# A change to a kernel

A Trainium2 kernel in raw Bass. Each change is traced through the code before it is run; then its result is given, and at the end why.

## The inputs

From the reference program:

~~~python
D_MODEL = 1024
BATCH = 1
SEQ = 512
DEPTH = 1
PLE_DIM = 256
HEAD_DIM = 64
D_CONF = 3 * D_MODEL // 8
D_SHORT = 3 * D_MODEL // 8
D_POOL = D_MODEL - D_CONF - D_SHORT
D_IN = 2 * D_CONF + 3 * D_SHORT + D_POOL
IN_SPLITS = tuple(int(v) for v in np.cumsum([D_CONF, D_CONF, D_SHORT, D_SHORT, D_SHORT]))
CONF_KERNEL = 31
SHORT_KERNEL = 3
POOL_WINDOWS = (2, 4, 8, 16)
N_POOL_GROUPS = len(POOL_WINDOWS)
POOL_GROUP = D_POOL // N_POOL_GROUPS
N_EXPERTS = 32
TOP_K = 4
D_EXPERT = D_MODEL
SWIGLU_LIMIT = 7.0
SWIGLU_ALPHA = 1.702
MOE_BLOCK = 128
LN_EPS = 1e-5
DEEPNORM_ALPHA = float((2 * DEPTH) ** 0.25)
DEEPNORM_BETA = float((8 * DEPTH) ** -0.25)
ATTN_WIDTH = D_MODEL // 2
ATTN_HEADS = 8
ATTN_HEAD_DIM = ATTN_WIDTH // ATTN_HEADS
DILATED_PAIRS = ((128, 1), (512, 4), (2048, 16))
ATTN_BLOCK = 128
ROPE_THETA = 10000.0
HGRN_WIDTH = D_MODEL - ATTN_WIDTH
HGRN_EXPAND = 128
HGRN_HEADS = HGRN_WIDTH // HGRN_EXPAND
HGRN_CHUNK = 16
NORM_EPS = 1e-6
def setup_inputs(seed=0):
    out = dict(first_inputs(seed))
    for name, value in second_inputs(seed + 1).items():
        if name != "x":
            out[name + "_2"] = value
    return out
def setup_inputs(seed=0):
    import zlib
    import numpy as np
    out = dict(_drawn_inputs(seed))
    spreads = {}
    factors = {'conv_a_b': 2.698,
     'ln_a_b': 3.908,
     'router_b': 2.71,
     'b_gate_up': 7.932,
     'b_down': 5.238,
     'norm1_w_2': 4.296,
     'hgrn_norm_w_2': 6.846,
     'norm2_w_2': 13.47,
     'final_norm_w_2': 7.444}
    for name, (base, spread) in spreads.items():
        noise = np.random.default_rng([zlib.crc32(name.encode()), seed]).standard_normal(out[name].shape)
        drawn = base * np.exp(spread * noise) if base else spread * noise
        out[name] = __import__('jax').numpy.asarray(drawn.astype(out[name].dtype))
    for name, factor in factors.items():
        out[name] = (out[name] * factor).astype(out[name].dtype)
    return out
~~~

## The kernel

This version passes the check below. Parts that the changes do not touch are left out, as marked.

~~~python
from contextlib import ExitStack
import numpy as np
import concourse.bass as bass
from concourse import mybir
ALU = mybir.AluOpType
ACT = mybir.ActivationFunctionType
AX = mybir.AxisListType
F32 = mybir.dt.float32
F32R = mybir.dt.float32r
I32 = mybir.dt.int32
U32 = mybir.dt.uint32
P = 128
S = 512
D = 1024
KT = D // P
TT = S // P
C_CONF = 384
NC_T = C_CONF // P
D_POOL = 256
CONV_A = 31
CONV_B = 3
POOL_PAD = 16
E = 32
TOPK = 4
ALPHA = float(2 ** 0.25)
LN_EPS = 1e-5
NORM_EPS = 1e-6
LIMIT = 7.0
SW_ALPHA = 1.702
CAP = 96
BLOCKS = (S * TOPK + E * (CAP - 1)) // CAP
TABLE = BLOCKS + 2
LEAST_BLOCKS = -(-S * TOPK // CAP)
MAX_PER_EXPERT = -(-S // CAP)
META = 64
NB_META = 56
META_T = META - 1
NO_ROW = 2 * TOPK * S
META_LAST = META - 2
GU_CHUNKS = 4
HALVES = 3 * GU_CHUNKS
RAW = 6
PAIRS = 4
HEADS = 8
DH = 64
SCALE = DH ** -0.5
HG_HEADS = 4
LEVELS = 9
AHEAD = 4
TILE_LEVELS = 7
FFN = 2816
FFN_T = FFN // P
NEG = -1.0e30
RING = 6
CH = 4096
HW = CH // 2
PRE = 10
PRE_SLOT = [0, 1, 2, 3, 4, 5, 3, 4, 5, 3]
RING2 = 3
POST = 9
FFN_HALVES = FFN_T + FFN_T // 2
FRAW = 3
FPAIRS = 3
PAR = {}
# ... lines 65 to 71 left out
N_PAR = _at
class Steps:
    def __init__(self, eng, sem, base=0):
        self.eng, self.sem, self.base, self.n = eng, sem, base, 0
    def __call__(self, ins):
        self.mark(ins)
        self.wait()
    def mark(self, ins):
        ins.then_inc(self.sem, 1)
        self.n += 1
    def wait(self):
        self.eng.wait_ge(self.sem, self.base + self.n)
def build(nc, a):
    ctx = ExitStack()
    with ctx:
        def sb(name, shape, dt=F32):
            return ctx.enter_context(nc.sbuf_tensor(name, shape, dt))
        def sem(name):
            return ctx.enter_context(nc.semaphore(name))
        with nc.sbuf_tensor("ring_r", [P, RING * CH], F32R) as ring_r, nc.sbuf_tensor("room_r", [P, 24576], F32R) as room_r:
            pass
        ring = sb("ring", [P, RING * CH])
        room = sb("room", [P, 24576])
# ... lines 95 to 105 left out
        bank = [ctx.enter_context(nc.psum_tensor(f"bank{i}", [P, 512], F32)) for i in range(8)]
        def v(at, n):
            return room[:, at:at + n]
        def vr(at, n):
            return room_r[:, at:at + n]
        def slot(n):
            return ring[:, n * CH:(n + 1) * CH]
        def pcol(name, n=0):
            return par[:, PAR[name] + n:PAR[name] + n + 1]
        eps_ln, eps_rms = pcol("eps", 0), pcol("eps", 1)
        ident = cst[:, 0:P]
        ones = cst[:, P:2 * P]
        before = cst[:, 2 * P:3 * P]
        xT = v(0, KT * S).rearrange("p (k t) -> p k t", k=KT)
        z = v(4096, 17 * S).rearrange("p (j t) -> p j t", j=17)
        UP = 544
        upad = v(12800, NC_T * UP).rearrange("p (i t) -> p i t", i=NC_T)
        cpad = v(14432, NC_T * 516).rearrange("p (i t) -> p i t", i=NC_T)
        PP = S + POOL_PAD
# ... lines 125 to 129 left out
        AV, AG, CG, BV, BG, PL = [0, 2, 4], [1, 3, 5], [6, 8, 10], [7, 9, 11], [14, 15, 16], [12, 13]
# ... lines 131 to 138 left out
        GT = v(9216, S)
# ... lines 140 to 161 left out
        diag_gate = v(14336, TT * TOPK * P).rearrange("p (c t) -> p c t", c=TT * TOPK)
        raw_w = [ring[:, n * HW:(n + 1) * HW] for n in range(RAW)]
        pair = [ring_r[:, n * CH:(n + 1) * CH] for n in (4, 5, 3)] + [vr(20480, CH)]
        w_hi = [q[:, 0:HW] for q in pair]
        w_lo = [q[:, HW:CH] for q in pair]
        yk = [t.rearrange("p (k d) -> p k d", k=TOPK) for t in (v(9216, CH), v(4096, CH), slot(4), slot(5))]
        idx_tok = sb("idx_tok", [P, 1], U32)
# ... lines 169 to 195 left out
        AT = ring[:, 4 * CH:6 * CH].rearrange("p (h j t) -> p h j t", h=HG_HEADS, j=TT)
# ... lines 197 to 208 left out
        u2T_hi = vr(0, KT * S).rearrange("p (k t) -> p k t", k=KT)
        u2T_lo = vr(20480, KT * S).rearrange("p (k t) -> p k t", k=KT)
        fraw_w = [ring[:, n * HW:(n + 1) * HW] for n in (0, 1, 6)]
        fpair = [ring_r[:, n * CH:(n + 1) * CH] for n in (5, 1, 2)]
        f_hi = [q[:, 0:HW] for q in fpair]
        f_lo = [q[:, HW:CH] for q in fpair]
        kt_hi, kt_lo = (ring_r[:, at:at + 4 * S].rearrange("p (k t) -> p k t", k=4) for at in (4 * CH, 4 * CH + HW))
        fact = v(4096, FFN_T * S).rearrange("p (f t) -> p f t", f=FFN_T)
        fsig = v(15360, 2 * S).rearrange("p (a t) -> p a t", a=2)
        outt = hn
        h_dram = nc.dram_tensor("h_rows", (S, D), F32).ap()
        y_dram = nc.dram_tensor("expert_rows", (TOPK * S, D), F32).ap()
        slot_dram = nc.dram_tensor("slot_rows", (TABLE * CAP, 2), U32).ap()
        names = """xT_in consts_in xtok_in start_in ln1_rows_in late_in table_zeroed h_out scattered y_out z_ready z_evac
            pads_ready conv_ready sq_ready mean_ready var_ready std_ready ln_a_ready sgl_ready pool_in_ready
            pool_ready pool_out_ready mixT_ready mix_ready mix_evac v1_ready s1_ready hn_ready hT_done_a
            hT_done_v hnT_ready h_ready router_ready mask_ready pos_ready e_ready ex_ready meta_ready dest_ready
            gm_ready gT_ready GT_ready pleg_ready plep_ready ple_parts ple_evac bdn_ready bdn_done idx_in
            idx_kept tok_kept rows_in bias_in bias_hi bias_split sel_ready hi_done lo_dve lo_pool half_used evac_done
            sig_done act_ready xt_ready x_hi x_lo turned act_hi act_lo y_copied diag_ready combined acc_done ln2_rows_in fin_row_in c2_in v2_ready s2_ready x2_ready ss_ready
            un_ready unT_ready uT_done_a uT_done_v p_ready p_evac hsig_ready rot_done fK_ready lv_ready lv_upd
            lv_copied asum_ready p_evac_v vt_ready vt_evac o_ready o_evac osq_ready oms_ready ostd_ready
            hmix_ready sc_ready sc_done e2_ready pn_ready pt_ready pt_evac pv_ready pv_evac o2_ready h3_ready
            ss3_ready un3_ready unT3_ready u2T_hi u2T_lo f_ready fs_ready f_evac fhi_done flo_done kt_hi kt_lo fd_ready h4_ready
            ss4_ready out_ready out_written pool_waited dve_steps act_steps pool_steps moe_dve lb_ready
            lbe_ready""".split()
        s = {n: sem(n) for n in names}
        chunk_in = [sem(f"chunk_in{n}") for n in range(RING)]
        raw_in = [sem(f"raw_in{n}") for n in range(RAW)]
        yk_in = [sem(f"yk_in{n}") for n in range(TT)]
        swap_in = [sem(f"swap_in{n}") for n in range(2)]
        pre_used = ([("z_ready", 4), ("z_ready", 8), ("z_ready", 12), ("z_ready", 16), ("z_ready", 17),
                     ("mix_ready", 7), ("mix_ready", 8), ("pleg_ready", 7), ("pleg_ready", 8), ("plep_ready", 8)])
        post_used = ([("p_ready", 4 * (c + 1)) for c in range(5)] + [("vt_ready", 4), ("vt_ready", 8)]
                     + [("o2_ready", 7), ("o2_ready", 8)])
        assert len(pre_used) == PRE and len(post_used) == POST
        def chunk_cols(n):
            return {4: KT * P, 9: 2 * D}.get(n, CH)
        def chunk(eng, n):
            q = PRE_SLOT[n]
            eng.wait_ge(chunk_in[q], 16 * PRE_SLOT[0:n + 1].count(q))
            return slot(q)
        def split_by_pool(i):
            return i % 4 == 3
        def split_count(b, i):
            if split_by_pool(i):
                return s["lo_pool"], b * (HALVES // 4) + (i // 4 + 1)
            return s["lo_dve"], b * (HALVES - HALVES // 4) + (i - i // 4 + 1)
        def chunk2(eng, n):
            q = n % RING2
            eng.wait_ge(chunk_in[q], 16 * (PRE_SLOT.count(q) + n // RING2 + 1))
            return slot(n % RING2)
        def xt_bank(b, q):
            return bank[6 + q] if isinstance(b, int) and b == 0 else bank[4 + q]
        def ffn_used(f):
            return 2 * f + 2 if f < FFN_T else 2 * FFN_T + (f - FFN_T) + 1
        block = ctx.enter_context(nc.Block())
        @block.sync
        def _(sp):
            sp.dma_start(xT[:, 0:KT // 2, :], a["xT"][:, 0:KT // 2 * S].rearrange("p (k t) -> p k t", k=KT // 2))\
              .then_inc(s["start_in"], 16)
            sp.dma_start(slot(0)[:, 0:CH // 2], a["wd"][0, :, 0:CH // 2]).then_inc(s["start_in"], 16)
            sp.dma_start(xT[:, KT // 2:KT, :], a["xT"][:, KT // 2 * S:KT * S].rearrange("p (k t) -> p k t", k=KT // 2))\
              .then_inc(s["xT_in"], 16)
            sp.dma_start(slot(0)[:, CH // 2:CH], a["wd"][0, :, CH // 2:CH]).then_inc(chunk_in[0], 16)
            for n in range(1, PRE):
# ... lines 275 to 277 left out
                if q in PRE_SLOT[0:n]:
                    name, count = pre_used[max(m for m in range(n) if PRE_SLOT[m] == q)]
                    sp.wait_ge(s[name], count)
                sp.dma_start(slot(q)[:, 0:chunk_cols(n)], a["wd"][n, :, 0:chunk_cols(n)]).then_inc(chunk_in[q], 16)
            sp.wait_ge(s["meta_ready"], 3)
            T = sp.value_load(meta[0:1, META_T:META_T + 1], min_val=LEAST_BLOCKS, max_val=BLOCKS)
            last = sp.value_load(meta[0:1, META_LAST:META_LAST + 1], min_val=LEAST_BLOCKS - 1, max_val=BLOCKS - 1)
            def block_loads(b, first):
                expert = sp.value_load(meta[0:1, bass.ts(b, 1)], min_val=0, max_val=E - 1)
                for i in range(HALVES):
                    if i >= RAW:
                        sp.wait_ge(*split_count(b, i - RAW))
                    elif not first:
                        sp.wait_ge(*split_count(b - 1, i + HALVES - RAW))
                    sp.dma_start(raw_w[i % RAW], a["wmoe"][bass.ts(expert, 1), i].rearrange("o p n -> (o p) n"))\
                      .then_inc(raw_in[i % RAW], 16)
            block_loads(0, True)
            sp.wait_ge(s["h_ready"], 2 * TT)
# ... lines 296 to 300 left out
            for n in range(POST):
                if n == 0:
                    sp.wait_ge(s["half_used"], last * HALVES + (RAW + 2))
                elif n >= RING2:
                    sp.wait_ge(s[post_used[n - RING2][0]], post_used[n - RING2][1])
# ... lines 306 to 328 left out
        def _(pool):
            step = Steps(pool, s["pool_steps"])
            places_row = places[0:CAP, :, :].rearrange("p n o -> p (n o)")
            step.mark(pool.memset(upad[:, :, 0:CONV_A - 1], 0.0))
            step.mark(pool.memset(cpad[:, :, 0:CONV_B - 1], 0.0))
            step.mark(pool.memset(ppad[:, :, 0:POOL_PAD], 0.0))
            pool.memset(pwin[:, :, 0:POOL_PAD], 0.0).then_inc(s["pads_ready"], 1)
            step.mark(pool.memset(places[:, :, 0:1], NO_ROW))
            step(pool.memset(places[:, :, 1:2], 0))
            pool.dma_start(slot_dram.rearrange("(p n) o -> p (n o)", p=CAP), places_row).then_inc(s["table_zeroed"], 16)
# ... lines 339 to 346 left out
            pool.wait_ge(s["hnT_ready"], KT)
            pool.dma_start(braw, a["bgu"]).then_inc(s["bias_in"], 16)
            pool.wait_ge(s["table_zeroed"], 16)
            pool.wait_ge(s["dest_ready"], 1)
# ... lines 351 to 354 left out
                                            pairs[:, 2 * c:2 * c + 2], None).then_inc(s["scattered"], 16)
            pool.wait_ge(s["scattered"], 16 * TT * TOPK)
            pool.dma_start(places_row, slot_dram.rearrange("(p n) o -> p (n o)", p=CAP)).then_inc(s["idx_in"], 16)
            pool.wait_ge(s["idx_in"], 16)
            pool.wait_ge(s["h_out"], 16 * TT)
            pool.wait_ge(s["meta_ready"], 3)
            T = pool.value_load(meta[0:1, META_T:META_T + 1], min_val=LEAST_BLOCKS, max_val=BLOCKS)
            def wait_counted(name, value):
                pool.wait_ge(s[name], value)
                pool.sem_inc(s["pool_waited"], 1)
            def gather(b):
                pool.tensor_copy(idx_tok[0:CAP, :], places[0:CAP, bass.ds(b, 1), 1]).then_inc(s["tok_kept"], 1)
                wait_counted("tok_kept", b + 1)
                pool.indirect_dma_start(xg[0:CAP, :], None, h_dram,
                                        bass.IndirectOffsetOnAxis(ap=idx_tok[0:CAP, :], axis=0))\
                    .then_inc(s["rows_in"], 16)
            def select(b):
                pool.tensor_copy(sel_cur, sel_all[:, bass.ds(b, 1)].broadcast_to([P, CAP])).then_inc(s["sel_ready"], 1)
            def split_lo(b, i):
                wait_counted("hi_done", b * HALVES + (i + 1))
                pool.tensor_tensor(w_lo[i % PAIRS], raw_w[i % RAW], w_hi[i % PAIRS].bitcast(F32), ALU.subtract)\
                    .then_inc(s["lo_pool"], 1)
            def rows_out(b):
                wait_counted("y_copied", b * 2 + 2)
                wait_counted("idx_kept", b + 1)
                pool.indirect_dma_start(y_dram, bass.IndirectOffsetOnAxis(ap=idx_row[0:CAP, :], axis=0),
                                        y_sb[0:CAP, :], None, bounds_check=TOPK * S - 1, oob_is_err=False)\
                    .then_inc(s["y_out"], 16)
            def block_pool(b, first):
                if not first:
                    rows_out(b - 1)
                split_lo(b, 3)
                wait_counted("rows_in", b * 16 + 16)
                wait_counted("xt_ready", b + 1)
                gather(b + 1)
                split_lo(b, 7)
                if not first:
                    wait_counted("y_out", b * 16)
                pool.tensor_copy(idx_row[0:CAP, :], places[0:CAP, bass.ds(b, 1), 0]).then_inc(s["idx_kept"], 1)
                wait_counted("half_used", b * HALVES + 2 * GU_CHUNKS)
                select(b + 1)
                split_lo(b, 11)
            gather(0)
            select(0)
            pool.wait_ge(s["ple_evac"], 2 * TT)
            pool.wait_ge(s["plep_ready"], 2 * TT)
            for c in range(TT * TOPK):
                i, k = divmod(c, TOPK)
                ins = pool.tensor_scalar(diag_gate[:, c, :], ident, gate[:, i, k:k + 1], None, ALU.mult)
            ins.then_inc(s["diag_ready"], 1)
            block_pool(0, True)
            with pool.Fori(1, BLOCKS + 1) as b:
                with pool.If(b <= T):
                    with pool.If(b < T):
                        block_pool(b, False)
                    with pool.If(b == T):
                        rows_out(b - 1)
        @block.scalar
        def _(act):
            step = Steps(act, s["act_steps"])
            act.dma_start(par[:, :], a["par"]).then_inc(s["consts_in"], 16)
            act.dma_start(cst[:, :], a["cst"]).then_inc(s["consts_in"], 16)
# ... lines 417 to 461 left out
            def split_hi(b, i, first=False):
                act.wait_ge(raw_in[i % RAW], b * (16 * HALVES // RAW) + 16 * (i // RAW + 1))
                if not first or i >= PAIRS:
                    act.wait_ge(s["half_used"], b * HALVES + (i - PAIRS + 1))
                act.activation(w_hi[i % PAIRS], raw_w[i % RAW], ACT.Copy).then_inc(s["hi_done"], 1)
            def gathered_hi(b):
                act.wait_ge(s["xt_ready"], b + 1)
                for q in range(2):
                    ins = act.activation(xT_hi[:, 4 * q:4 * q + 4, 0:CAP],
                                         xt_bank(b, q)[:, 0:4 * CAP].rearrange("p (k s) -> p k s", k=4), ACT.Copy)
                ins.then_inc(s["x_hi"], 1)
            def ple_gate(g):
                act.wait_ge(s["pleg_ready"], g + 1)
                if g >= 4:
                    act.wait_ge(s["ple_evac"], g - 3)
                act.activation(sgate[g % 4], bank[1 + g % 2][:, :], ACT.Sigmoid)
                act.wait_ge(s["plep_ready"], g + 1)
                act.activation(pproj[g % 4], bank[3 + g % 2][:, :], ACT.Copy).then_inc(s["ple_parts"], 1)
            act.wait_ge(s["h_ready"], 2 * TT)
            act.wait_ge(s["hnT_ready"], KT)
            for g in range(2 * TT):
                ple_gate(g)
                if g == 2 * TT - 2:
                    split_hi(0, 0, True)
                if g == 4:
                    act.wait_ge(s["gT_ready"], 1)
                    act.activation(GT[0:E, :], bank[6][0:E, :], ACT.Copy).then_inc(s["GT_ready"], 1)
                if g == 1:
                    act.wait_ge(s["bias_in"], 16)
                    act.activation(bias_tab, braw, ACT.Copy).then_inc(s["bias_hi"], 1)
            act.wait_ge(s["meta_ready"], 3)
            T = act.value_load(meta[0:1, META_T:META_T + 1], min_val=LEAST_BLOCKS, max_val=BLOCKS)
            def sigmoids(b, c):
                act.wait_ge(s["evac_done"], b * GU_CHUNKS + (c + 1))
                act.activation(sig_sb[0:CAP, c % 2, :], gu_sb[0:CAP, c % 2, 0:256], ACT.Sigmoid, scale=SW_ALPHA)\
                   .then_inc(s["sig_done"], 1)
            def turned_hi(b, c):
                act.wait_ge(s["turned"], b * GU_CHUNKS + (c + 1))
                act.activation(actT_hi[:, 2 * c:2 * c + 2, 0:CAP],
                               bank[2 + c % 2][:, 0:2 * CAP].rearrange("p (k s) -> p k s", k=2), ACT.Copy)\
                   .then_inc(s["act_hi"], 1)
            def outputs(b):
                act.wait_ge(s["half_used"], b * HALVES + HALVES)
                act.wait_ge(s["idx_kept"], b + 1)
                for n in range(2):
                    act.activation(y_sb[0:CAP, n * 512:(n + 1) * 512], bank[6 + n][0:CAP, :], ACT.Copy)\
                       .then_inc(s["y_copied"], 1)
            def first_part(b, first=False):
                for i in range(9):
                    split_hi(b, i + 3, first)
                    if i >= 2 and i % 2 == 0:
                        sigmoids(b, i // 2 - 1)
                    if i >= 4 and i % 2 == 0:
                        turned_hi(b, i // 2 - 2)
                gathered_hi(b + 1)
            act.wait_ge(s["plep_ready"], 2 * TT)
            gathered_hi(0)
            for i in range(1, 3):
                split_hi(0, i, True)
            act.wait_ge(s["bias_split"], 1)
            act.wait_ge(s["ple_evac"], 2 * TT)
            first_part(0, True)
            with act.Fori(1, BLOCKS + 1) as b:
                with act.If(b <= T):
                    with act.If(b < T):
                        split_hi(b, 0)
                        turned_hi(b - 1, GU_CHUNKS - 1)
                        split_hi(b, 1)
                        split_hi(b, 2)
                        outputs(b - 1)
                        first_part(b)
                    with act.If(b == T):
                        turned_hi(b - 1, GU_CHUNKS - 1)
                        outputs(b - 1)
            for i in range(TT):
# ... lines 537 to 583 left out
            def probs_out(h):
                act.wait_ge(s["pt_ready"], TT * (h + 1))
                if h >= 1:
                    act.wait_ge(s["pv_ready"], h)
                for j in range(TT):
                    ins = act.activation(pTa[:, j, j * P:S], bank[2 + j][:, j * P:S], ACT.Copy)
                ins.then_inc(s["pt_evac"], 1)
            def head_out(h):
                act.wait_ge(s["pv_ready"], h + 1)
                lo = (h % 2) * DH
                act.activation(mixed[lo:lo + DH, h // 2, :], bank[6 + h % 2][lo:lo + DH, :], ACT.Copy)\
                   .then_inc(s["pv_evac"], 1)
# ... lines 596 to 610 left out
            def ffn_hi(f):
                act.wait_ge(chunk_in[3 + f % FRAW], 16 * (PRE_SLOT.count(3 + f % FRAW) + f // FRAW + 1))
                if f >= FPAIRS:
                    act.wait_ge(s["f_ready"], ffn_used(f - FPAIRS))
                elif f >= 1:
                    act.wait_ge(s["o2_ready"], 2 * TT)
                act.activation(f_hi[f % FPAIRS], fraw_w[f % FRAW], ACT.Copy).then_inc(s["fhi_done"], 1)
            def tile_hi(k):
                act.wait_ge(s["f_evac"], k + 1)
                if k >= 4:
                    act.wait_ge(s["f_ready"], ffn_used(FFN_T + (k - 4) // 2))
                act.activation(kt_hi[:, k % 4, :], fact[:, k, :], ACT.Copy).then_inc(s["kt_hi"], 1)
# ... lines 623 to 654 left out
        def _(pe):
            def accumulate(out, pairs):
                n = len(pairs)
                for k, (lhsT, rhs) in enumerate(pairs):
                    ins = pe.matmul(out, lhsT, rhs, start=(k == 0), stop=(k == n - 1))
                return ins
            pe.wait_ge(s["start_in"], 32)
            w0 = slot(0).rearrange("p (k c) -> p k c", k=KT)
# ... lines 663 to 744 left out
            def gathered(b):
                pe.wait_ge(s["rows_in"], b * 16 + 16)
                for k in range(KT):
                    ins = pe.transpose(xt_bank(b, k // 4)[:, (k % 4) * CAP:(k % 4 + 1) * CAP],
                                       xg[0:CAP, k * P:(k + 1) * P], ident[0:CAP, 0:CAP])
                ins.then_inc(s["xt_ready"], 1)
# ... lines 751 to 756 left out
            T = pe.value_load(meta[0:1, META_T:META_T + 1], min_val=LEAST_BLOCKS, max_val=BLOCKS)
            pe.wait_ge(s["ple_parts"], 2 * TT)
            pe.wait_ge(s["bias_split"], 1)
            def product(out, x_hi, x_lo, w_hi, w_lo, start, stop):
                pe.matmul(out, x_hi, w_hi, start=start, stop=False, skip_group_check=True)
                pe.matmul(out, x_hi, w_lo, start=False, stop=False, skip_group_check=True)
                return pe.matmul(out, x_lo, w_hi, start=False, stop=stop, skip_group_check=True)
            def turn(b, c):
                pe.wait_ge(s["act_ready"], b * GU_CHUNKS + (c + 1))
                if c >= 2:
                    pe.wait_ge(s["act_lo"], b * GU_CHUNKS + (c - 1))
                for r in range(2):
                    ins = pe.transpose(bank[2 + c % 2][:, r * CAP:(r + 1) * CAP],
                                       act_sb[0:CAP, c % 2, r * P:(r + 1) * P], ident[0:CAP, 0:CAP])
                ins.then_inc(s["turned"], 1)
            def block_pe(b, first):
                pe.wait_ge(s["x_lo"], b + 1)
                pe.wait_ge(s["sel_ready"], b + 1)
                for i in range(2 * GU_CHUNKS):
                    c = i // 2
                    out = bank[c % 2][0:CAP, :]
                    if i % 2 == 0:
                        if not first or c >= 2:
                            pe.wait_ge(s["evac_done"], b * GU_CHUNKS + (c - 1))
                        pe.matmul(out, sel_cur, bias_tab[:, c * 512:(c + 1) * 512], start=True, stop=False,
                                  skip_group_check=True)
                    pe.wait_ge(*split_count(b, i))
                    hi, lo = (w[i % PAIRS].rearrange("p (k c) -> p k c", k=4) for w in (w_hi, w_lo))
                    for q in range(4):
                        k = 4 * (i % 2) + q
                        ins = product(out, xT_hi[:, k, 0:CAP], xT_lo[:, k, 0:CAP], hi[:, q, :], lo[:, q, :],
                                      False, k == KT - 1)
                    ins.then_inc(s["half_used"], 1)
                    if first:
                        if i >= 2:
# ... lines 792 to 798 left out
                for d in range(GU_CHUNKS):
# ... lines 800 to 802 left out
                    elif d == 0:
                        pe.wait_ge(s["y_copied"], b * 2)
                    pe.wait_ge(s["act_lo"], b * GU_CHUNKS + (d + 1))
                    pe.wait_ge(*split_count(b, i))
                    hi, lo = (w[i % PAIRS].rearrange("p (r c) -> p r c", r=2) for w in (w_hi, w_lo))
                    for r in range(2):
                        k = 2 * d + r
                        for n in range(2):
                            ins = product(bank[6 + n][0:CAP, :], actT_hi[:, k, 0:CAP], actT_lo[:, k, 0:CAP],
                                          hi[:, r, n * 512:(n + 1) * 512], lo[:, r, n * 512:(n + 1) * 512],
                                          k == 0, k == KT - 1)
                    ins.then_inc(s["half_used"], 1)
                    if d == 1:
                        turn(b, GU_CHUNKS - 1)
# ... lines 817 to 820 left out
            pe.wait_ge(s["x_lo"], T + 1)
            pe.wait_ge(s["act_lo"], T * GU_CHUNKS)
            pe.wait_ge(s["y_copied"], T * 2)
            pe.wait_ge(s["diag_ready"], 1)
# ... lines 825 to 895 left out
            def hgrn_out(h):
                if h >= 2:
                    pe.wait_ge(s["osq_ready"], h - 1)
                for j in range(TT):
                    ins = pe.matmul(bank[2 + h % 2][:, j * P:S], i_tok[:, j, h * P:(h + 1) * P], AT[:, h, j, j * P:S],
                                    start=(j == 0), stop=(j == TT - 1), skip_group_check=True)
                ins.then_inc(s["o_ready"], 1)
            def hgrn_ms(h):
                pe.wait_ge(s["osq_ready"], h + 1)
                if h >= 2:
                    pe.wait_ge(s["ostd_ready"], h - 1)
                accumulate(bank[4 + h % 2][:, :], [(ones, osq[:, h % 2, :])]).then_inc(s["oms_ready"], 1)
# ... lines 908 to 914 left out
            def scores(u):
                h, i = divmod(u, TT)
                lo = (h % 2) * DH
                m = h // 2
                if u >= 2:
                    pe.wait_ge(s["sc_done"], u - 1)
                pe.matmul(bank[u % 2][:, 0:(i + 1) * P], qkT[lo:lo + DH, m, i * P:(i + 1) * P],
                          qkT[lo:lo + DH, 4 + m, 0:(i + 1) * P], start=True, stop=True).then_inc(s["sc_ready"], 1)
            def probs_T(u):
                h, i = divmod(u, TT)
                pe.wait_ge(s["pn_ready"], u + 1)
                if i == 0 and h >= 1:
                    pe.wait_ge(s["pt_evac"], h)
                for j in range(i + 1):
                    ins = pe.transpose(bank[2 + j][:, i * P:(i + 1) * P], ex[:, u % AHEAD, j * P:(j + 1) * P], ident)
                ins.then_inc(s["pt_ready"], 1)
            def head_values(h):
                lo = (h % 2) * DH
                pe.wait_ge(s["pt_evac"], h + 1)
                if h >= 2:
                    pe.wait_ge(s["pv_evac"], h - 1)
                for j in range(TT):
                    ins = pe.matmul(bank[6 + h % 2][lo:lo + DH, j * P:S], v_tok[:, j, h * DH:(h + 1) * DH],
                                    pTa[:, j, j * P:S], start=(j == 0), stop=(j == TT - 1), skip_group_check=True)
                ins.then_inc(s["pv_ready"], 1)
# ... lines 940 to 994 left out
        def _(dve):
            step = Steps(dve, s["dve_steps"])
            def shifted_sum(out, buf, lo, shift, hi=P):
                return dve.tensor_tensor(out[lo:hi], buf[lo:hi, POOL_PAD:PP], buf[lo:hi, POOL_PAD - shift:PP - shift],
                                         ALU.add)
            dve.wait_ge(s["consts_in"], 16 * 9)
# ... lines 1001 to 1012 left out
            def short(i):
                dve.wait_ge(s["z_evac"], 8 + 2 * i)
                step(dve.tensor_tensor(cpad[:, i, CONV_B - 1:CONV_B - 1 + S], z[:, CG[i], :], z[:, BV[i], :], ALU.mult))
                o = z[:, CG[i], :]
                for k in range(CONV_B):
                    w = pcol("conv_b_w", i * CONV_B + k)
                    if k == 0:
                        step(dve.tensor_scalar(o, cpad[:, i, 0:S], w, None, ALU.mult))
                    else:
                        step(dve.scalar_tensor_tensor(o, cpad[:, i, k:k + S], w, o, ALU.mult, ALU.add))
# ... lines 1023 to 1026 left out
            for i in range(NC_T):
                dve.tensor_tensor(z[:, AV[i], :], z[:, AV[i], :], mu_a, ALU.subtract).then_inc(s["mean_ready"], 1)
            for i in range(2):
                win, src, dst = pwin[:, i, :], ppad[:, i, :], z[:, PL[i], :]
# ... lines 1031 to 1036 left out
                step(shifted_sum(dst, win, P // 2, 2 if i == 0 else 8))
                step.mark(dve.tensor_tensor(dst[0:P // 2], win[0:P // 2, POOL_PAD:PP], invcnt[0:P // 2, i, :], ALU.mult))
                step(dve.tensor_tensor(dst[P // 2:P], dst[P // 2:P], invcnt[P // 2:P, i, :], ALU.mult))
                dve.tensor_tensor(dst, dst, src[:, POOL_PAD:PP], ALU.subtract).then_inc(s["pool_in_ready"], 1)
            dve.wait_ge(s["std_ready"], 1)
            step(dve.reciprocal(rs_a, rs_a))
# ... lines 1043 to 1046 left out
            for i in range(NC_T):
                dve.wait_ge(s["z_evac"], BG[i] + 1)
                step.mark(dve.tensor_tensor(z[:, BG[i], :], z[:, BG[i], :], z[:, CG[i], :], ALU.mult))
            for i in range(NC_T):
                dve.wait_ge(s["sgl_ready"], i + 1)
                dve.tensor_tensor(z[:, AV[i], :], z[:, AV[i], :], z[:, AG[i], :], ALU.mult).then_inc(s["mixT_ready"], 1)
            dve.wait_ge(s["xtok_in"], 16)
            def row_stats(i, src, ready):
                for q in range(2):
                    step.mark(dve.bn_stats(stats[:, q, :], src[:, q * 512:(q + 1) * 512]))
                step.wait()
                dve.bn_aggr(mva[:, i, :], stats[:, :, :].rearrange("p a b -> p (a b)")).then_inc(ready, 1)
            for i in range(TT):
# ... lines 1060 to 1068 left out
                step(dve.reciprocal(rstd[:, i:i + 1], rstd[:, i:i + 1]))
                dve.tensor_scalar(hn[:, i, :], hn[:, i, :], mva[:, i, 0:1], rstd[:, i:i + 1], ALU.subtract, ALU.mult)\
                   .then_inc(s["hn_ready"], 1)
            for k in range(1, KT, 2):
# ... lines 1073 to 1078 left out
            for i in range(TT):
                step(dve.max(mv8[:, i, :], logit[:, i, :]))
                step(dve.max_index(mi8[:, i, :], mv8[:, i, :], logit[:, i, :]))
            step(dve.tensor_copy(mif[:, :, :], mi8[:, :, :]))
            step(dve.tensor_tensor(oh, eiota[:, :].unsqueeze(1).unsqueeze(1).broadcast_to([P, TT, TOPK, E]),
                                   mif[:, :, 0:TOPK].unsqueeze(3).broadcast_to([P, TT, TOPK, E]), ALU.is_equal))
            dve.tensor_reduce(mask, oh.rearrange("p i k e -> p i e k"), AX.X, ALU.add).then_inc(s["mask_ready"], 1)
            dve.tensor_tensor(gate[:, :, :], mv8[:, :, 0:TOPK], mv8[:, :, 0:1].broadcast_to([P, TT, TOPK]), ALU.subtract)\
               .then_inc(s["e_ready"], 1)
            dve.wait_ge(s["ex_ready"], 1)
# ... lines 1089 to 1100 left out
            step(dve.tensor_tensor_scan(end, ones[:, 0:E], nblk, 0.0, ALU.mult, ALU.add))
            step(dve.tensor_tensor(first_slot, end, nblk, ALU.subtract))
            step(dve.tensor_scalar(first_slot, first_slot, float(CAP), None, ALU.mult))
            step(dve.tensor_tensor(pos, bank[5][:, 0:TT * E].rearrange("p (i e) -> p i e", i=TT),
# ... lines 1105 to 1110 left out
            step(dve.tensor_scalar(whole, whole, 12582912.0, None, ALU.add))
            step(dve.tensor_scalar(whole, whole, 12582912.0, None, ALU.subtract))
            step(dve.tensor_scalar(whole, whole, float(1 - CAP * TABLE), None, ALU.mult))
            step(dve.scalar_tensor_tensor(destf[:, :], destf[:, :], float(TABLE), whole, ALU.mult, ALU.add))
            dve.tensor_copy(dest[:, :], destf[:, :]).then_inc(s["dest_ready"], 1)
            be = cmp_be.rearrange("p (b e) -> p b e", e=E)
            step(dve.tensor_tensor(be, end.unsqueeze(1).broadcast_to([P, NB_META, E]),
                                   blockid[:, 0:NB_META].unsqueeze(2).broadcast_to([P, NB_META, E]), ALU.is_le))
            step(dve.tensor_reduce(metaf[:, 0:NB_META], be, AX.X, ALU.add))
            step(dve.tensor_scalar(metaf[:, 0:NB_META], metaf[:, 0:NB_META], float(E - 1), None, ALU.min))
            step(dve.tensor_scalar(sel_all, metaf[:, 0:NB_META], pcol("expert"), None, ALU.is_equal))
            dve.tensor_copy(meta[0:1, 0:NB_META], metaf[0:1, 0:NB_META]).then_inc(s["meta_ready"], 1)
            step(dve.tensor_scalar(metaf[0:1, META_LAST:META_LAST + 1], end[0:1, E - 1:E], -1.0, None, ALU.add))
            dve.tensor_copy(meta[0:1, META_LAST:META_LAST + 1], metaf[0:1, META_LAST:META_LAST + 1])\
               .then_inc(s["meta_ready"], 1)
            dve.tensor_copy(meta[0:1, META_T:META], end[0:1, E - 1:E]).then_inc(s["meta_ready"], 1)
            dve.wait_ge(s["bias_hi"], 1)
            dve.tensor_tensor(bias_tab[E:2 * E, :], braw[E:2 * E, :], bias_tab[E:2 * E, :].bitcast(F32), ALU.subtract)\
               .then_inc(s["bias_split"], 1)
            def split_lo(b, i):
                if not split_by_pool(i):
                    dve.wait_ge(s["hi_done"], b * HALVES + (i + 1))
                    dve.tensor_tensor(w_lo[i % PAIRS], raw_w[i % RAW], w_hi[i % PAIRS].bitcast(F32), ALU.subtract)\
                       .then_inc(s["lo_dve"], 1)
            dve.wait_ge(s["h_out"], 16 * TT)
            for g in range(2 * TT):
                i, n = divmod(g, 2)
                part = acc[:, i, n * 512:(n + 1) * 512]
                dve.wait_ge(s["ple_parts"], g + 1)
                dve.tensor_tensor(plet, sgate[g % 4], pproj[g % 4], ALU.mult).then_inc(s["ple_evac"], 1)
                dve.wait_ge(s["ple_evac"], g + 1)
                dve.wait_ge(s["h_ready"], 2 * i + 2)
                step(dve.scalar_tensor_tensor(part, part, ALPHA, plet, ALU.mult, ALU.add))
                if g == 2 * TT - 2:
                    split_lo(0, 0)
            dve.wait_ge(s["meta_ready"], 3)
            T = dve.value_load(meta[0:1, META_T:META_T + 1], min_val=LEAST_BLOCKS, max_val=BLOCKS)
            def gathered_lo(b):
                dve.wait_ge(s["x_hi"], b + 1)
                for q in range(2):
                    ins = dve.tensor_tensor(xT_lo[:, 4 * q:4 * q + 4, 0:CAP],
                                            xt_bank(b, q)[:, 0:4 * CAP].rearrange("p (k s) -> p k s", k=4),
                                            xT_hi[:, 4 * q:4 * q + 4, 0:CAP].bitcast(F32), ALU.subtract)
                ins.then_inc(s["x_lo"], 1)
            def turned_lo(b, c):
                dve.wait_ge(s["act_hi"], b * GU_CHUNKS + (c + 1))
                dve.tensor_tensor(actT_lo[:, 2 * c:2 * c + 2, 0:CAP],
                                  bank[2 + c % 2][:, 0:2 * CAP].rearrange("p (k s) -> p k s", k=2),
                                  actT_hi[:, 2 * c:2 * c + 2, 0:CAP].bitcast(F32), ALU.subtract)\
                   .then_inc(s["act_lo"], 1)
            def gates(b, c):
                own = Steps(dve, s["moe_dve"], b * (2 * GU_CHUNKS) + 2 * c)
                gu, ug = gu_sb[0:CAP, c % 2, :], ug_sb[0:CAP, c % 2, :]
                dve.wait_ge(s["half_used"], b * HALVES + (2 * c + 2))
                dve.tensor_scalar(gu, bank[c % 2][0:CAP, :], LIMIT, None, ALU.min).then_inc(s["evac_done"], 1)
                dve.wait_ge(s["evac_done"], b * GU_CHUNKS + (c + 1))
                own(dve.tensor_scalar(ug, gu[:, 256:512], -LIMIT, 1.0, ALU.max, ALU.add))
                own.mark(dve.tensor_tensor(ug, ug, gu[:, 0:256], ALU.mult))
            def activations(b, c):
                dve.wait_ge(s["moe_dve"], b * (2 * GU_CHUNKS) + 2 * c + 2)
                dve.wait_ge(s["sig_done"], b * GU_CHUNKS + (c + 1))
                dve.tensor_tensor(act_sb[0:CAP, c % 2, :], ug_sb[0:CAP, c % 2, :], sig_sb[0:CAP, c % 2, :], ALU.mult)\
                   .then_inc(s["act_ready"], 1)
            def first_part(b, first=False):
                for i in range(9):
                    if first and i >= 1:
                        part = acc[:, (i - 1) // 2, (i - 1) % 2 * 512:((i - 1) % 2 + 1) * 512]
                        dve.wait_ge(s["bdn_ready"], i)
                        dve.tensor_tensor(part, part, bank[6 + (i - 1) % 2][:, :], ALU.add).then_inc(s["bdn_done"], 1)
                    if i >= 2 and i % 2 == 0:
                        gates(b, i // 2 - 1)
                    split_lo(b, i + 3)
                    if i >= 2 and i % 2 == 0:
                        activations(b, i // 2 - 1)
                    if i >= 4 and i % 2 == 0:
                        turned_lo(b, i // 2 - 2)
                gathered_lo(b + 1)
            gathered_lo(0)
            for i in range(1, 3):
                split_lo(0, i)
            first_part(0, True)
            with dve.Fori(1, BLOCKS + 1) as b:
                with dve.If(b <= T):
                    with dve.If(b < T):
                        split_lo(b, 0)
                        turned_lo(b - 1, GU_CHUNKS - 1)
                        split_lo(b, 1)
                        split_lo(b, 2)
                        first_part(b)
                    with dve.If(b == T):
                        turned_lo(b - 1, GU_CHUNKS - 1)
            def combine(i):
                for n in range(2):
                    part = acc[:, i, n * 512:(n + 1) * 512]
                    dve.wait_ge(s["combined"], 2 * i + n + 1)
                    dve.tensor_tensor(part, part, bank[2 * i + n][:, :], ALU.add).then_inc(s["acc_done"], 1)
                dve.wait_ge(s["acc_done"], 2 * i + 2)
                row_stats(i, acc[:, i, :], s["v2_ready"])
            def second_norm(i):
                if i == 0:
                    dve.wait_ge(s["ln2_rows_in"], 32)
                dve.wait_ge(s["v2_ready"], i + 1)
                dve.scalar_tensor_tensor(acc[:, i, :], acc[:, i, :], mva[:, i, 0:1], rowvec[:, 0:D], ALU.subtract, ALU.mult)\
                   .then_inc(s["x2_ready"], 1)
                dve.wait_ge(s["s2_ready"], i + 1)
                step(dve.reciprocal(rstd[:, i:i + 1], rstd[:, i:i + 1]))
                dve.wait_ge(s["x2_ready"], 2 * i + 1)
                dve.scalar_tensor_tensor(h2[:, i, :], acc[:, i, :], rstd[:, i:i + 1], rowvec[:, D:2 * D], ALU.mult, ALU.add)\
                   .then_inc(s["x2_ready"], 1)
            def first_rms(i):
                dve.wait_ge(s["ss_ready"], 2 * i + 2)
                step(dve.reciprocal(rstd[:, 4 + i:5 + i], rstd[:, 4 + i:5 + i]))
                dve.tensor_scalar(un[:, i, :], h2[:, i, :], rstd[:, 4 + i:5 + i], None, ALU.mult).then_inc(s["un_ready"], 1)
# ... lines 1224 to 1234 left out
            e0, e1, top, lb, lb1 = (small[:, n * H4:(n + 1) * H4] for n in range(5))
            step(dve.tensor_tensor(top, l0, l1, ALU.max))
            step(dve.tensor_tensor(e0, l0, top, ALU.subtract))
            dve.tensor_tensor(e1, l1, top, ALU.subtract).then_inc(s["lb_ready"], 1)
            dve.wait_ge(s["lbe_ready"], 1)
            step(dve.tensor_tensor(top, e0, e1, ALU.add))
# ... lines 1241 to 1243 left out
            for j in range(4):
                part = hQ[:, j * S:(j + 1) * S]
                dve.wait_ge(s["hsig_ready"], j + 1)
                dve.tensor_tensor(part, part, bank[j % 2][:, :], ALU.mult).then_inc(s["p_evac_v"], 1)
            step.mark(dve.memset(AT, 0.0))
            for j in range(4):
                part = hF[:, j * S:(j + 1) * S]
# ... lines 1251 to 1254 left out
            def rotate(m):
                dve.wait_ge(s["p_evac"], m + 1)
                if m == 0:
                    dve.wait_ge(s["c2_in"], 32)
                step.mark(dve.tensor_tensor(qkT[:, m, :], raw[:, m % 2, :], cosT, ALU.mult))
                dve.wait_ge(swap_in[m % 2], 64 * (m // 2 + 1))
                step(dve.tensor_tensor(swp[:, m % 2, :], swp[:, m % 2, :], sinT, ALU.mult))
                dve.tensor_tensor(qkT[:, m, :], qkT[:, m, :], swp[:, m % 2, :], ALU.add).then_inc(s["rot_done"], 1)
            for n in range(LEVELS + 1):
# ... lines 1264 to 1268 left out
                elif n < LEVELS:
                    L = 1 << (n - 1)
# ... lines 1271 to 1273 left out
                    N = HG_HEADS * S // (2 * L)
                    dve.wait_ge(s["lv_upd"], n)
                    step.mark(dve.tensor_tensor(tot[n], tv[:, :, 0], tv[:, :, 1], ALU.mult))
                    step.mark(dve.tensor_tensor(qv[:, :, 1, :], qv[:, :, 1, :],
                                                tv[:, :, 0:1].broadcast_to([P, N, L]), ALU.mult))
                    dve.tensor_tensor(kv[:, :, 0, :], kv[:, :, 0, :], tv[:, :, 1:2].broadcast_to([P, N, L]), ALU.mult)\
# ... lines 1280 to 1308 left out
            def masked(u):
                i = u % TT
                w = (i + 1) * P
                a4 = u % AHEAD
                top, bias = att_s[:, a4:a4 + 1], att_s[:, 2 * AHEAD + a4:2 * AHEAD + a4 + 1]
                dve.wait_ge(s["sc_ready"], u + 1)
                step(dve.tensor_tensor_reduce(sc[:, a4, 0:w], bank[u % 2][:, 0:w], madd[:, S - w:S], 1.0, NEG * 4,
                                              ALU.add, ALU.max, top))
                dve.tensor_scalar(bias, top, -SCALE, None, ALU.mult).then_inc(s["sc_done"], 1)
            def weighted(u):
                i = u % TT
                w = (i + 1) * P
                a4 = u % AHEAD
                total = att_s[:, AHEAD + a4:AHEAD + a4 + 1]
                dve.wait_ge(s["e2_ready"], u + 1)
                step(dve.tensor_tensor_reduce(ex[:, a4, 0:w], ex[:, a4, 0:w], ctab[:, S - w:S], 1.0, 0.0,
                                              ALU.mult, ALU.add, total))
                step(dve.reciprocal(total, total))
                dve.tensor_scalar(ex[:, a4, 0:w], ex[:, a4, 0:w], total, None, ALU.mult).then_inc(s["pn_ready"], 1)
# ... lines 1328 to 1333 left out
            def ffn_lo(f):
                dve.wait_ge(s["fhi_done"], f + 1)
                dve.tensor_tensor(f_lo[f % FPAIRS], fraw_w[f % FRAW], f_hi[f % FPAIRS].bitcast(F32), ALU.subtract)\
                   .then_inc(s["flo_done"], 1)
            def tile_lo(k):
                dve.wait_ge(s["kt_hi"], k + 1)
                dve.tensor_tensor(kt_lo[:, k % 4, :], fact[:, k, :], kt_hi[:, k % 4, :].bitcast(F32), ALU.subtract)\
                   .then_inc(s["kt_lo"], 1)
# ... lines 1342 to 1351 left out
            for k in range(KT):
                dve.wait_ge(s["u2T_hi"], k + 1)
                dve.scalar_tensor_tensor(u2T_lo[:, k, :], bank[k][:, :], pcol("norm2", k), u2T_hi[:, k, :].bitcast(F32),
                                         ALU.mult, ALU.subtract).then_inc(s["u2T_lo"], 1)
            for f in range(FFN_T):
                ffn_lo(f + 1)
# ... lines 1358 to 1381 left out
def constants():
# ... lines 1383 to 1404 left out
    for n in range(TILE_LEVELS):
        L = 1 << n
# ... lines 1407 to 1409 left out
def kernel(**inputs):
# ... lines 1411 to 1413 left out
    def cols(w, tiles):
        w = w.reshape(w.shape[0] // P, P, -1, P)[:, :, tiles, :]
        return w.transpose(1, 0, 2, 3).reshape(P, -1)
    def per_channel(w):
        n = w.shape[0]
        return w.reshape(n, -1, P).transpose(2, 1, 0).reshape(P, -1)
    def pack(chunks):
        out = np.zeros((len(chunks), P, CH), np.float32)
        for n, c in enumerate(chunks):
            out[n, :, 0:c.shape[1]] = c
        return out
# ... lines 1425 to 1433 left out
    gu = x["w_gate_up"][0].reshape(E, 2, 4, P, 2, GU_CHUNKS, 2, P)
    gu = gu.transpose(0, 5, 1, 3, 2, 4, 6, 7).reshape(E, 2 * GU_CHUNKS, P, HW)
# ... lines 1436 to 1445 left out
    arrays["par"] = np.concatenate(
        [per_channel(x["conv_a_w"][0]), per_channel(x["conv_a_b"]), per_channel(x["ln_a_g"]), per_channel(x["ln_a_b"]),
# ... lines 1448 to 1450 left out
         np.tile(np.array([[LN_EPS, NORM_EPS]], np.float32), (P, 1)), c.pop("expert")], axis=1)
# ... lines 1452 to 1470 left out
    for k, val in arrays.items():
        handles[k[3:]] = nc.dram_tensor(k, val.shape, mybir.dt.from_np(val.dtype), kind="ExternalInput").ap()
    handles["out"] = nc.dram_tensor("out_0", (S, D), F32, kind="ExternalOutput").ap()
# ... lines 1474 to 1477 left out
~~~

## The check

Each version is built for the chip and then run in the instruction-level simulator with its race detector on. The run must end, and the outputs must be finite and agree with the reference within bounds. A version can fail by a data race, a semaphore race, a deadlock, NaN or inf, wrong values, a read of memory that it has not written, or a refusal by the build. The simulator fills memory that was never written with NaN and refuses most reads of bytes that still belong to an earlier tile.

## Change 1, to the kernel above

~~~diff
--- before.py
+++ after.py
@@ -224,7 +224,7 @@
             pool_ready pool_out_ready mixT_ready mix_ready mix_evac v1_ready s1_ready hn_ready hT_done_a
             hT_done_v hnT_ready h_ready router_ready mask_ready pos_ready e_ready ex_ready meta_ready dest_ready
             gm_ready gT_ready GT_ready pleg_ready plep_ready ple_parts ple_evac bdn_ready bdn_done idx_in
-            idx_kept tok_kept rows_in bias_in bias_hi bias_split sel_ready hi_done lo_dve lo_pool half_used evac_done
+            idx_kept tok_kept rows_in bias_in bias_hi bias_split sel_ready hi_done lo_dve gate_in half_used evac_done
             sig_done act_ready xt_ready x_hi x_lo turned act_hi act_lo y_copied diag_ready combined acc_done ln2_rows_in fin_row_in c2_in v2_ready s2_ready x2_ready ss_ready
             un_ready unT_ready uT_done_a uT_done_v p_ready p_evac hsig_ready rot_done fK_ready lv_ready lv_upd
             lv_copied asum_ready p_evac_v vt_ready vt_evac o_ready o_evac osq_ready oms_ready ostd_ready
@@ -248,12 +248,8 @@
             q = PRE_SLOT[n]
             eng.wait_ge(chunk_in[q], 16 * PRE_SLOT[0:n + 1].count(q))
             return slot(q)
-        def split_by_pool(i):
-            return i % 4 == 3
         def split_count(b, i):
-            if split_by_pool(i):
-                return s["lo_pool"], b * (HALVES // 4) + (i // 4 + 1)
-            return s["lo_dve"], b * (HALVES - HALVES // 4) + (i - i // 4 + 1)
+            return s["lo_dve"], b * HALVES + (i + 1)
         def chunk2(eng, n):
             q = n % RING2
             eng.wait_ge(chunk_in[q], 16 * (PRE_SLOT.count(q) + n // RING2 + 1))
@@ -370,10 +366,6 @@
                     .then_inc(s["rows_in"], 16)
             def select(b):
                 pool.tensor_copy(sel_cur, sel_all[:, bass.ds(b, 1)].broadcast_to([P, CAP])).then_inc(s["sel_ready"], 1)
-            def split_lo(b, i):
-                wait_counted("hi_done", b * HALVES + (i + 1))
-                pool.tensor_tensor(w_lo[i % PAIRS], raw_w[i % RAW], w_hi[i % PAIRS].bitcast(F32), ALU.subtract)\
-                    .then_inc(s["lo_pool"], 1)
             def rows_out(b):
                 wait_counted("y_copied", b * 2 + 2)
                 wait_counted("idx_kept", b + 1)
@@ -383,17 +375,14 @@
             def block_pool(b, first):
                 if not first:
                     rows_out(b - 1)
-                split_lo(b, 3)
                 wait_counted("rows_in", b * 16 + 16)
                 wait_counted("xt_ready", b + 1)
                 gather(b + 1)
-                split_lo(b, 7)
                 if not first:
                     wait_counted("y_out", b * 16)
                 pool.tensor_copy(idx_row[0:CAP, :], places[0:CAP, bass.ds(b, 1), 0]).then_inc(s["idx_kept"], 1)
                 wait_counted("half_used", b * HALVES + 2 * GU_CHUNKS)
                 select(b + 1)
-                split_lo(b, 11)
             gather(0)
             select(0)
             pool.wait_ge(s["ple_evac"], 2 * TT)
@@ -492,7 +481,7 @@
             act.wait_ge(s["meta_ready"], 3)
             T = act.value_load(meta[0:1, META_T:META_T + 1], min_val=LEAST_BLOCKS, max_val=BLOCKS)
             def sigmoids(b, c):
-                act.wait_ge(s["evac_done"], b * GU_CHUNKS + (c + 1))
+                act.wait_ge(s["gate_in"], b * GU_CHUNKS + (c + 1))
                 act.activation(sig_sb[0:CAP, c % 2, :], gu_sb[0:CAP, c % 2, 0:256], ACT.Sigmoid, scale=SW_ALPHA)\
                    .then_inc(s["sig_done"], 1)
             def turned_hi(b, c):
@@ -1128,10 +1117,9 @@
             dve.tensor_tensor(bias_tab[E:2 * E, :], braw[E:2 * E, :], bias_tab[E:2 * E, :].bitcast(F32), ALU.subtract)\
                .then_inc(s["bias_split"], 1)
             def split_lo(b, i):
-                if not split_by_pool(i):
-                    dve.wait_ge(s["hi_done"], b * HALVES + (i + 1))
-                    dve.tensor_tensor(w_lo[i % PAIRS], raw_w[i % RAW], w_hi[i % PAIRS].bitcast(F32), ALU.subtract)\
-                       .then_inc(s["lo_dve"], 1)
+                dve.wait_ge(s["hi_done"], b * HALVES + (i + 1))
+                dve.tensor_tensor(w_lo[i % PAIRS], raw_w[i % RAW], w_hi[i % PAIRS].bitcast(F32), ALU.subtract)\
+                   .then_inc(s["lo_dve"], 1)
             dve.wait_ge(s["h_out"], 16 * TT)
             for g in range(2 * TT):
                 i, n = divmod(g, 2)
@@ -1159,15 +1147,15 @@
                                   actT_hi[:, 2 * c:2 * c + 2, 0:CAP].bitcast(F32), ALU.subtract)\
                    .then_inc(s["act_lo"], 1)
             def gates(b, c):
-                own = Steps(dve, s["moe_dve"], b * (2 * GU_CHUNKS) + 2 * c)
+                own = Steps(dve, s["moe_dve"], b * GU_CHUNKS + c)
                 gu, ug = gu_sb[0:CAP, c % 2, :], ug_sb[0:CAP, c % 2, :]
                 dve.wait_ge(s["half_used"], b * HALVES + (2 * c + 2))
-                dve.tensor_scalar(gu, bank[c % 2][0:CAP, :], LIMIT, None, ALU.min).then_inc(s["evac_done"], 1)
+                dve.tensor_scalar(gu[:, 0:256], bank[c % 2][0:CAP, 0:256], LIMIT, None, ALU.min).then_inc(s["gate_in"], 1)
+                own(dve.tensor_scalar(ug, bank[c % 2][0:CAP, 256:512], -LIMIT, LIMIT, ALU.max, ALU.min))
+                dve.wait_ge(s["gate_in"], b * GU_CHUNKS + (c + 1))
+                dve.scalar_tensor_tensor(ug, ug, 1.0, gu[:, 0:256], ALU.add, ALU.mult).then_inc(s["evac_done"], 1)
                 dve.wait_ge(s["evac_done"], b * GU_CHUNKS + (c + 1))
-                own(dve.tensor_scalar(ug, gu[:, 256:512], -LIMIT, 1.0, ALU.max, ALU.add))
-                own.mark(dve.tensor_tensor(ug, ug, gu[:, 0:256], ALU.mult))
             def activations(b, c):
-                dve.wait_ge(s["moe_dve"], b * (2 * GU_CHUNKS) + 2 * c + 2)
                 dve.wait_ge(s["sig_done"], b * GU_CHUNKS + (c + 1))
                 dve.tensor_tensor(act_sb[0:CAP, c % 2, :], ug_sb[0:CAP, c % 2, :], sig_sb[0:CAP, c % 2, :], ALU.mult)\
                    .then_inc(s["act_ready"], 1)
~~~

### Trace

1. The hunks in order.
 - Names: `lo_pool` becomes `gate_in`, so the semaphore total is unchanged.
 - `split_by_pool` goes; `split_count` returns `lo_dve`, `b * HALVES + (i + 1)`.
 - Pool: `split_lo` is removed, with its calls for halves 3, 7 and 11 and their three `hi_done` waits.
 - ACT: `sigmoids` waits on `gate_in`.
 - DVE: `split_lo` serves all 12 halves, writing `w_lo[i % 4]`, including half 3 in room columns 22528 to 24575.
 - `gates`: two clamps read the two 256-column parts of `bank[c % 2]`, then one `scalar_tensor_tensor` finishes `ug`. `moe_dve` base is `b * GU_CHUNKS + c`; `evac_done` moves to the last instruction.
 - `activations` loses its `moe_dve` wait.

2. Counts of `lo_dve`. In block 0, DVE emits split 0 in the ple loop, 1 and 2 afterwards, then `first_part` gives 3 to 11 for i = 0 to 8: 12 in all. Block 5 starts at 60 and its half 3 needs 64, the fourth increment. The final half of block T-1 needs 12T. Each increment comes from DVE in half order, and the Trainium skill ("PSUM — Partial Sum Buffer") gives VectorE's queue as strict FIFO. With CAP 96, BLOCKS is 5088 // 96 = 53, so the top is 636, the same value `hi_done` and `half_used` can already reach. The counts fit.

3. Can SP overwrite a raw half too early? Half 9 reuses raw slot 3 and waits `split_count(b, 3)` = 12b + 4. For half 3 of block b it waits `split_count(b-1, 9)` = 12(b-1) + 10. DVE reaches each increment only after `hi_done` for that half, so both the ACT and DVE reads of the slot precede the load. The post-phase waits partly left out cannot be checked, but the printed one uses `half_used`, whose meaning is unchanged.

4. Are the DVE writes to `w_lo` ordered against PE? For half 7 in pair 3, DVE waits `hi_done` 12b + 8. ACT wrote that `w_hi` after `half_used` 12b + 4, meaning half 3 was consumed. For half 3 of a later block ACT has waited `half_used` 12b. PE reads half 7 only after `lo_dve` 12b + 8. In block 0 the first use of pair 3 follows ACT's waits on `plep_ready`, `bias_split` and `ple_evac`, inherited by DVE through `hi_done` 4. The new writer therefore has the old protection.

5. Does the extra DVE work close a cycle? At i = 0 DVE does split 3: hi 3 needs no use count in block 0. In block b, ACT reaches it after `outputs(b-1)`, which needs `half_used` 12b. PE's halves 8 to 11 of block b-1 need `lo_dve` 12b and `act_lo` 4b. DVE issued split 11 at the previous i = 8, and executes `turned_lo(b-1, 3)` right after split 0 of block b, before split 3. That split 0 needs ACT hi 0, which waits `half_used` 12b - 3, the completion of half 8, not half 9 or the final turn. `idx_kept` b comes from Pool, whose new path has fewer waits. No cycle here.

6. Middle and last splits. At i = 4, `gates(b, 1)` needs `half_used` 12b + 4, and split 7 needs hi 7, gated on the same value. ACT emits hi 7 before `sigmoids(b, 1)`, so it does not wait for that trip's activations. At i = 8, `gates(b, 3)` needs 12b + 8 and split 11 needs hi 11 on the same value. PE halves 4 and 5 need `evac_done` 4b + 1 from `gates(b, 0)` at i = 2; halves 6 and 7 need 4b + 2 from i = 4. In block 0, DVE waits `bdn_ready` i at step i with splits through i + 2 already issued. The exact turn and bias placement in `block_pe` is partly left out. On printed lines the DVE stream supplies every split no later relative to its other waits than PE needs; split 7 also still precedes `turned_lo(b, 0)`.

7. Pool's removed waits. `hi_done` 12b + 4, + 8 and + 12 go. `gather(b+1)` overwrites `xg` and `idx_tok`: `rows_in` 16(b+1) closes the old DMA's read of the indices and `xt_ready` b + 1 closes PE's read of `xg`. `idx_row` is protected by `y_out` 16b. `select(b+1)` overwrites `sel_cur` after `half_used` 12b + 8, beyond the last bias matmul at i = 6. None relied on a removed wait. `pool_waited` gets three fewer increments per block, and no printed line waits on it.

8. `gates` in detail, c = 0, b = 0: `half_used` 2; the gate clamp raises `gate_in` to 1. The up clamp raises `moe_dve` from 0 to 1, and `own` waits for 1. Then `gate_in` 1 is waited, the combine raises `evac_done` to 1, and DVE waits for 1. At b = 5, c = 3 the `moe_dve` base is 23 with target 24, matching 23 earlier increments. Both operands of the combine are complete before it reads them.

9. Could PE reuse the bank while DVE still reads it? `evac_done` comes from the combine, which starts only after both bank reads completed. PE at block b, c = 0 waits 4b - 1, the previous c = 2 on bank 0; c = 1 waits 4b, the previous c = 3 on bank 1. Both reads are behind the increment PE sees. Meanwhile, of the two gate/up banks, PE writes only the other, and ACT's sigmoid reads SBUF.

10. Could the dropped `moe_dve` wait expose `ug` to a stale read? `activations` reads it after `gates` waited for its own `evac_done`, now posted by the final `ug` write. The sigmoid reads only `gu_sb[..., 0:256]`, written before `gate_in`; simultaneous ACT and DVE reads there do not conflict. Reuse of that part by c + 2 follows `sig_done` c + 1 in `activations`. The no-longer-written columns 256 to 511 have no printed reader.

11. Reuse of `ug_sb`: c = 2 writes the buffer read by `activations(b, 0)`. Between them stands `turned_lo(b, 0)` at i = 4, reached through `act_hi`, `turned` and `act_ready` 4b + 1. For block b, c = 1, the preceding c = 3 is closed by `turned_lo(b-1, 3)`. The up clamp may start immediately after the gate clamp because its output is separate.

12. Arithmetic and operands: old value is (max(min(up, 7), -7) + 1) × min(gate, 7). New value is (clamp(up) + 1) × min(gate, 7), identical. Each clamp has one fp32 PSUM input and an SBUF output at partition 0; the combine has two SBUF inputs starting at the same partition, shape [96, 256]. The Trainium skill ("VectorE: DVE Perf Modes") advises the same start quadrant, which holds. Moving fp32 subtraction from GPSIMD to DVE keeps the SBUF operands legal and the residual meaning unchanged.

13. The forecast is a pass. The riskiest new access is the second read of `bank[c % 2]` before PE overwrites it; `own(...)` before the instruction that increments `evac_done` closes it. The remaining risk is a hidden dependency in the omitted part of `block_pe`.

Verdict before the run: it passes the check (chance of passing: 93 in 100).

### Result

The version failed with a data race.

~~~text
RaceCondition: Single-core race (core 0)
WRITE(room) without proper synchronization with prior op READ(room) which is Pool instruction #220, but this WRITE is only synchronized with Pool instructions through #219. The current op is SDMA packets on HWDGE queue of SP (qSPDynamicHW) engines 0,1,2,3,4,5,6,7,8,9,10,11,12,13,14,15 (#401 on engine 0).
Prior Instruction I-601 :  PL TensorCopy out=[dt.float32r@room_r_set+7680:[[24576, 128], [1, 96]]] in=[dt.float32@room_set:R[Pool_tmp_606][[24576, 128], [0, 96]]]  update:S[sel_ready]++1
Current Instruction I-303 :  SP DMACopy out=[dt.float32@room_set+4096:[[24576, 128], [1024, 4], [1, 1024]]] in=[dt.float32@expert_rows_set+131072:[[1024, 128], [524288, 4], [1, 1024]]] queue=qSPDynamicHW mode=Copy oob_is_err=True cce_op=AluOpType.bypass single_packet=False ant_dge_precooked=True  update:S[yk_in1]+=16
~~~

## Trying a fix

Pool #220, a TensorCopy raising `sel_ready`, is a `select` call: it reads `sel_all` and writes `sel_cur` at room column 7680. The SP DMA I-303 loads `expert_rows` into room from column 4096, the `yk_in1` tile, ordered only after Pool #219, likely the `idx_kept` copy. The last block calls `select(T)`, whose `sel_ready` T + 1 no printed PE wait reads. Formerly Pool's half-11 split followed it, and PE's `lo_pool` wait carried that completion to `y_copied`. Deleting `split_lo(b, 11)` broke the chain. `rows_out` waits for `y_copied` and `idx_kept`, not `select`. SP likely waits for `y_out`, in a left-out line. The repair must put `select(b + 1)` before the scatter: waiting for `sel_ready` b + 2 in `rows_out(b)` covers every block and keeps splits on DVE.

~~~diff
--- before.py
+++ after.py
@@ -369,4 +369,5 @@
             def rows_out(b):
                 wait_counted("y_copied", b * 2 + 2)
+                wait_counted("sel_ready", b + 2)
                 wait_counted("idx_kept", b + 1)
                 pool.indirect_dma_start(y_dram, bass.IndirectOffsetOnAxis(ap=idx_row[0:CAP, :], axis=0),
~~~

`select(0)` gives 1 and `select(b + 1)` gives b + 2, always issued before `rows_out(b)`, so the wait adds no cycle. A later `select` comes after the wait and cannot race with it. The last scatter's `y_out` then carries both the `sel_all` read and the `sel_cur` write. The risks are SP's left-out wait not following `y_out`, and another overwrite that the deleted Pool splits had ordered; both seem small beside the direct match. Chance of passing: 88 in 100.

The patched version passed the check.

The run confirms that ordering `select(b + 1)` before the scatter closes the race; the patched version was not run on a chip. The patch cures the fault and keeps every split on DVE. It puts `select(b + 1)` before the scatter in every block, as the removed `lo_pool` chain did, though only the last block needs it. The try's "must" is too strong: a wait on SP for `sel_ready` T + 1 before the load would also order the last copy. That SP's load follows `y_out` stays a guess at left-out lines, though the pass fits it.

## Why change 1 failed

The deciding rule is in the Trainium skill ("GPSIMD Engine Reference"): an instruction's completion gates what waits on its semaphore, and issuing a later Pool instruction is no barrier between the cores. The last `select` raised a count that no printed line waits for.

Before the change, the half-11 split came after it on Pool and brought `lo_pool` to 3T. PE waited for that before half 11, and `half_used` and `y_copied` carried the order to `rows_out`.

Whether the order is missing on a chip too is not shown here. If it is, a late copy could overwrite loaded rows, but several PE halves lie between, so actual damage is unclear; not run.

The trace in hindsight. Step 7 went wrong. It says "None relied on a removed wait", and tests `select(b+1)` only against earlier readers of `sel_cur`. It assumed that removing Pool's splits removed only waits. The hunk also removed `.then_inc(s["lo_pool"], 1)` on the instruction after `select(b + 1)`, in the last block the only later Pool compute completion that PE awaited.

Counting `sel_ready` on the last trip would have shown it: `pe.wait_ge(s["sel_ready"], b + 1)` stops at T, one below the final count. PE's closing waits on `x_lo`, `act_lo`, `y_copied` and `diag_ready` do not include the last copy. The reuse is printed as well: `yk` contains `v(4096, CH)`, which is room columns 4096 to 8191 and holds `sel_cur`, at column 7680 by the message. The access that the message names is the copy's read, that of `sel_all`, whose place in `room` is on a left-out line. The same missing order leaves the write of `sel_cur` open.

Step 2 checked that `lo_dve` replaced the counts, but not what order the old `lo_pool` count carried. Step 13 named the second bank read as the riskiest access. Step 9 had closed that read rightly, and the patched version leaves it as it was.

To carry over. When work moves off an engine, list that engine's earlier instructions whose completion was implied only by the removed increment. Check the last trip's prefetch in particular, whose own semaphore value may have no waiter before its memory is reused.
